# A change to a kernel

A Trainium2 kernel in Tile. Each change is traced through the code before it is run; then its result is given, and at the end why.

## The inputs

From the reference program:

~~~python
D_MODEL = 1024
BATCH = 1
SEQ = 512
DEPTH = 1
HEAD_DIM = 64
Q_BLOCK = 128
A_HEADS = 4
A_PATTERNS = ((128, 1), (512, 4), (2048, 16))
A_GROUPS = 3
A_WIDTH = A_HEADS * HEAD_DIM
B_HEADS = 4
B_WIDTH = B_HEADS * HEAD_DIM
IDX_HEADS = 4
IDX_DIM = 64
TOPK_MAX = 256
C_HEADS = 4
C_WIDTH = C_HEADS * HEAD_DIM
C_LORA_W = 32
C_LORA_A = 32
C_LORA_G = 64
C_LORA_V = 16
C_IN = 3 * C_WIDTH + C_LORA_W + C_LORA_A + C_LORA_G
C_GN_EPS = 64e-5
D_HEADS = 4
D_INNER = D_HEADS * HEAD_DIM
D_GROUPS = 2
D_STATE = 64
D_CONV = 4
D_CHUNK = 128
D_XBC = D_INNER + 2 * D_GROUPS * D_STATE
D_NORM_EPS = 1e-5
N_BRANCH = 4
BRANCH_WIDTH = 256
N_EXPERT_GROUPS = 4
EXPERTS_PER_GROUP = 8
N_EXPERTS = N_EXPERT_GROUPS * EXPERTS_PER_GROUP
TOP_K_EXPERTS = 2
D_EXPERT = 512
MOE_BLOCK = 128
LN_EPS = 1e-5
DEEPNORM_ALPHA = (2 * DEPTH) ** 0.25
DEEPNORM_BETA = (8 * DEPTH) ** -0.25
IN_WIDTH = sum(size for _, size in IN_SEGMENTS)
_first_inputs = first_inputs
_narrow_inputs = first_inputs
def setup_inputs(seed=0):
    out = dict(first_inputs(seed))
    for name, value in second_inputs(seed + 1).items():
        if name != "x":
            out[name + "_2"] = value
    return out
def setup_inputs(seed=0):
    import zlib
    import numpy as np
    out = dict(_drawn_inputs(seed))
    spreads = {}
    factors = {'ctx_2': 8.0,
     'c_ctx_2': 5.579,
     'b_ada_2': 8.0,
     'g_attn_2': 8.0,
     'w_in_2': 3.884,
     'g_qa_2': 8.0,
     'w_uq_2': 8.0,
     'g_kva_2': 8.0,
     'w_ukv_2': 6.491,
     'g_mla_q_2': 8.0,
     'g_mla_k_2': 8.0,
     'g_na_q_2': 8.0,
     'g_na_k_2': 8.0,
     'rpb_2': 8.0,
     'w_mla_o_2': 6.539,
     'w_na_o_2': 4.628,
     'w_out_2': 3.965,
     'g_mlp_2': 6.758}
    for name, (base, spread) in spreads.items():
        noise = np.random.default_rng([zlib.crc32(name.encode()), seed]).standard_normal(out[name].shape)
        drawn = base * np.exp(spread * noise) if base else spread * noise
        out[name] = jnp.asarray(drawn.astype(out[name].dtype))
    for name, factor in factors.items():
        out[name] = (out[name] * factor).astype(out[name].dtype)
    return out
~~~

## The kernel

This version passes the check below. Parts that the changes do not touch are left out, as marked.

~~~python
import math
from contextlib import ExitStack
import numpy as np
import concourse.bass as bass
import concourse.tile as tile
from concourse import mybir
F32 = mybir.dt.float32
F32R = mybir.dt.float32r
I32 = mybir.dt.int32
U32 = mybir.dt.uint32
AF = mybir.ActivationFunctionType
OP = mybir.AluOpType
AX = mybir.AxisListType
D = 1024
T = 512
# ... lines 16 to 19 left out
def ap_of(t, offset, dims):
    return bass.AP(tensor=t.tensor, offset=t.offset + offset, ap=[list(d) for d in dims])
def make_consts():
# ... lines 23 to 47 left out
    t = np.arange(T)
    c["reset"] = np.broadcast_to((t % 64 != 0).astype(np.float32), (P, T)).copy()
# ... lines 50 to 76 left out
def pack_pv(I):
    col = lambda v: np.asarray(v).reshape(-1, 128).T
# ... lines 79 to 87 left out
def pack_pv2(I):
    out = []
    for l in range(2):
        col = lambda n: np.asarray(I[n])[l].reshape(-1, 128).T
# ... lines 92 to 96 left out
def pack_rope_gains(I):
    out = []
    for l in range(2):
        row = []
        for n in ("g_mla_q_2", "g_mla_k_2"):
            g = np.asarray(I[n])[l][64:96]
            row += [g, g[_SWAP]]
        out.append(np.concatenate(row))
# ... lines 105 to 121 left out
def rope_tables():
    f = (np.float32(10000.0) ** (-np.arange(8, dtype=np.float32) / np.float32(8))).astype(np.float32)
    p = np.arange(T).reshape(4, 128)
    ar = (p % 8).astype(np.float32)[:, :, None] * f
    ac = (p // 8).astype(np.float32)[:, :, None] * f
    C = np.concatenate([np.cos(ar), np.cos(ar), np.cos(ac), np.cos(ac)], 2)
# ... lines 128 to 133 stand in the diff
        nc = self.nc
        self.uid = 0
# ... lines 136 to 144 left out
        self.pp = es.enter_context(self.tc.tile_pool(name=self.nm("ps"), bufs=1, space=bass.MemoryType.PSUM))
    def nm(self, s):
        self.uid += 1
        return f"{s}_{self.uid}"
    def ps(self, tag="mm", shape=(128, 512)):
        b = self.ps_bufs[tag]
        return self.pp.tile(list(shape), F32, name=self.nm("p" + tag), tag=tag, bufs=b)
    def mm(self, out, lhsT, rhs, start, stop):
        self.nc.tensor.matmul(out, lhsT, rhs, start=start, stop=stop)
    def load_w(self, src2d, n0, n, kc=None, k0=0):
        if kc is None:
            kc = src2d.shape[0] // 128
        raw = self.wp.tile([128, kc, n], F32, name=self.nm("wr"), tag="wr", bufs=self.wr_bufs)
        self.nc.sync.dma_start(raw, src2d[k0:k0 + kc * 128, n0:n0 + n].rearrange("(c p) n -> p c n", p=128))
        return raw
    def split_w(self, raw, eng="sv"):
        kc, n = raw.shape[1], raw.shape[2]
        hi = self.wp.tile([128, kc, n], F32R, name=self.nm("wh"), tag="wh", bufs=self.wh_bufs)
        lo = self.wp.tile([128, kc, n], F32R, name=self.nm("wl"), tag="wl", bufs=self.wh_bufs)
# ... lines 164 to 169 left out
    def weights(self, src2d, n0, n, kc=None, k0=0):
        return self.split_w(self.load_w(src2d, n0, n, kc, k0))
# ... lines 172 to 178 left out
    def form_b(self, out, w, c0, m, x, kcs, tok):
        n = len(kcs)
        for i, k in enumerate(kcs):
            self.mm3(out, (w[0][:, i, c0:c0 + m], w[1][:, i, c0:c0 + m]),
                     (x[0][:, k, tok], x[1][:, k, tok]), i == 0, i == n - 1)
    def form_a(self, out, x, kcs, tok, w, c0, m):
        n = len(kcs)
        for i, k in enumerate(kcs):
# ... lines 187 to 191 left out
    def t512(self, dt=F32, shape=(128, 512)):
        return self.tpool.tile(list(shape), dt, name=self.nm("t"), tag="t512", bufs=self.t_bufs)
    def t1024(self, shape=(128, 1024), dt=F32):
        return self.tpool.tile(list(shape), dt, name=self.nm("t"), tag="t1024", bufs=self.t2_bufs)
    def small(self, shape, dt=F32, bufs=6):
        w = int(np.prod(shape[1:]))
        tag = "s8" if w <= 8 else "s32" if w <= 32 else "s128"
        return self.tpool.tile(list(shape), dt, name=self.nm("s"), tag=tag, bufs={"s8": 24, "s32": 12, "s128": 6}[tag])
    def block1_load(self, bp):
        nc, A = self.nc, self.A
# ... lines 202 to 204 left out
        w = sum(n for _, n in _PV)
# ... lines 206 to 211 left out
    def block1_xt(self, bp):
        nc, A = self.nc, self.A
        xh = bp.tile([128, 8, T], F32R, name="xth")
        xl = bp.tile([128, 8, T], F32R, name="xtl")
        xn = [self.t1024() for _ in range(4)]
# ... lines 217 to 224 left out
        self.win = A["w_in"][0]
    def proj_b(self, w, c0, m=128):
        p = self.ps()
        self.form_b(p[:m], w, c0, m, self.x, range(8), slice(0, T))
        return p
    def branch_c(self, ob):
        nc, pv, b = self.nc, self.pv, self.b
        V, S = nc.vector, nc.scalar
        lw = self.bp.tile([128, 256], F32, name="lora_w")
        nc.sync.dma_start(lw[0:32], self.A["c_w2"][0])
        nc.sync.dma_start(lw[32:64], self.A["c_a2"][0])
        nc.sync.dma_start(lw[64:128], self.A["c_g2"][0])
        def mixed(w, c0, j):
            p = self.proj_b(w, c0)
            raw = self.t512()
            S.copy(raw, p)
            d = self.t512()
            V.tensor_sub(d[:, 1:], raw[:, :T - 1], raw[:, 1:])
            V.tensor_scalar(d[:, 0:1], raw[:, 0:1], -1.0, None, op0=OP.mult)
            o = self.t512()
            V.scalar_tensor_tensor(o, d, pv["mu"][:, j:j + 1], raw, op0=OP.mult, op1=OP.add)
            return o
# ... lines 247 to 252 stand in the diff
        S.activation(act[64:128], lor[64:128], AF.Sigmoid)
        rkv = [[None] * 3 for _ in range(2)]
        for s in range(3):
# ... lines 256 to 263 stand in the diff
        cs = slice(128 * p, 128 * p + 128)
        col = lambda n: pv[n][:, p:p + 1]
        t512 = self.t512
        ch = lambda t: t.rearrange("p (c l) -> p c l", l=64)
        pu = self.ps("at")
        self.mm(pu, lw[0:32, cs], act[0:32], True, True)
        sg = t512()
        S.activation(sg, pu, AF.Sigmoid, bias=col("w0"))
        pa = self.ps("at")
        self.mm(pa, lw[32:64, cs], act[32:64], True, True)
        a = t512()
        S.activation(a, pa, AF.Sigmoid, bias=col("a0"))
        cum = t512()
        V.tensor_tensor_scan(cum, b["reset"], sg, 0.0, op0=OP.mult, op1=OP.add)
        W = t512()
        S.activation(W, cum, AF.Exp, scale=-EM05)
        Wi = t512()
        S.activation(Wi, cum, AF.Exp, scale=EM05)
        V.tensor_sub(sg, cum, sg)
        Wp = t512()
        S.activation(Wp, sg, AF.Exp, scale=-EM05)
        wr = t512()
# ... lines 286 to 291 stand in the diff
        S.activation(sq, kkr, AF.Square)
        pn = self.ps("at")
# ... lines 294 to 302 left out
        V.scalar_tensor_tensor(km, km, 1.0, k, op0=OP.add, op1=OP.mult)
# ... lines 304 to 308 left out
        Bh, Kh, BW, KW = t512(), t512(), t512(), t512()
        V.tensor_mul(Bh, bb, Wi)
# ... lines 311 to 316 stand in the diff
        self.mm(pb, b["blk1"], rkk, True, True)
        bonus = t512()
        V.tensor_mul(bonus, pb, v)
        units = [(h, c) for c in range(8) for h in range(2)]
        hs = lambda h: slice(64 * h, 64 * h + 64)
        t864 = lambda: ch(t512())
        p864 = lambda: ch(self.ps("at"))
# ... lines 324 to 336 left out
                p_ = self.ps("at").rearrange("p (c x) -> p c x", x=128)
# ... lines 338 to 343 left out
        def prod(lhsT, rhs):
            p_ = p864()
# ... lines 346 to 352 stand in the diff
        GT, RB = GB[:, :, 0:64], GB[:, :, 64:128]
        T1, TT = t864(), t864()
        V.tensor_tensor(T1, pg, u8(b["lev1n"]), op=OP.mult)
        V.tensor_tensor(T1, T1, u8(b["id64"]), op=OP.add)
# ... lines 357 to 365 stand in the diff
                T2 = t864()
                V.tensor_add(T2, T1, E)
                T1 = T2
# ... lines 369 to 374 stand in the diff
            p_ = self.ps("at").rearrange("p (c x) -> p c x", x=128)
            for c in range(4 * half, 4 * half + 4):
                for h in range(2):
# ... lines 378 to 383 stand in the diff
        V.tensor_tensor(PT, u8(b["id64"]), ch(W)[:, :, 63:64].to_broadcast([128, 8, 64]), op=OP.mult)
        V.tensor_tensor(PT, PT, prod(M1, BWn), op=OP.add)
# ... lines 386 to 388 left out
            self.mm(ph[hs(h), c], KWn[hs(h), c], Vn[hs(h), c], False, True)
        H = t864()
# ... lines 391 to 396 stand in the diff
            sn = self.small([128, 64])
            V.tensor_add(sn, pc, H[:, c])
            St.append(sn)
        py = p864()
        for h, c in units:
            if c:
# ... lines 403 to 408 stand in the diff
        self.mm(pm, b["blk1"], Y, True, True)
        V.scalar_tensor_tensor(Y, pm, -1.0 / 64, Y, op0=OP.mult, op1=OP.add)
        sq = t512()
        S.activation(sq, Y, AF.Square)
        pvr = self.ps("at")
        self.mm(pvr, b["blk1"], sq, True, True)
        rs = t512()
        S.activation(rs, pvr, AF.Sqrt, scale=1.0 / 64, bias=self.eps[64e-5])
# ... lines 417 to 420 left out
        pg2 = self.ps("at")
        self.mm(pg2, lw[64:128, cs], act[64:128], True, True)
        V.tensor_tensor(Y, Y, pg2, op=OP.mult)
        ob(p, Y)
    def branch_d(self, ob):
        nc, pv, b = self.nc, self.pv, self.b
        V, S = nc.vector, nc.scalar
        t512 = self.t512
        sel = b["sel"].rearrange("p (a x) -> p a x", x=128)
        selh = b["selh"].rearrange("p (a x) -> p a x", x=128)
        w = self.weights(self.win, 5060, 4)
        pd = self.ps()
        self.form_b(pd[0:4], w, 0, 4, self.x, range(8), slice(0, T))
        dt = t512()
        u, e, q = t512(), t512(), t512()
        R = slice(0, 4)
        V.tensor_scalar(u[R], pd[R], pv["dtb"][R], None, op0=OP.add)
        V.tensor_scalar(e[R], u[R], -1.0, None, op0=OP.mult)
        V.tensor_tensor(e[R], u[R], e[R], op=OP.min)
        S.activation(e[R], e[R], AF.Exp)
        V.tensor_scalar(q[R], e[R], 1.0, None, op0=OP.add)
        S.activation(dt[R], q[R], AF.Ln)
        V.tensor_scalar(q[R], q[R], 1.0, None, op0=OP.subtract)
        z = t512()
        V.tensor_scalar(z[R], q[R], 0.0, None, op0=OP.is_equal)
# ... lines 446 to 450 left out
        V.scalar_tensor_tensor(dt[R], u[R], 0.0, q[R], op0=OP.max, op1=OP.add)
# ... lines 452 to 454 left out
        cs = t512()
        V.tensor_scalar(u[R], dt[R], al[R], None, op0=OP.mult)
# ... lines 457 to 462 stand in the diff
        tok = self.small([128, 4, 3, 4])
        pt = self.ps("tr")
        for c in range(4):
            for i, src in enumerate((dt, cs, ce)):
# ... lines 467 to 470 left out
        def conv(w, c0, j):
            p = self.proj_b(w, c0)
# ... lines 473 to 476 left out
            for k in (2, 1, 0):
                s = 3 - k
                V.scalar_tensor_tensor(o[:, s:], raw[:, :T - s], pv["cw"][:, 4 * k + j:4 * k + j + 1], o[:, s:],
                                       op0=OP.mult, op1=OP.add)
            r = t512()
            S.activation(r, o, AF.Silu)
            return r
# ... lines 484 to 490 stand in the diff
            p = self.proj_b(w, 128 * g)
            z_ = t512()
# ... lines 493 to 503 left out
        for g in range(2):
            xd, xe = t512(), t512()
            p = nat(xT[g])
            V.tensor_tensor(hv(xd), hv(p), tok[:, :, 0, 2 * g:2 * g + 2][:, :, :, None].to_broadcast([128, 4, 2, 64]), op=OP.mult)
# ... lines 508 to 513 stand in the diff
            G = slice(64 * g, 64 * g + 64)
            for c in range(4):
                k = slice(128 * c, 128 * c + 128)
# ... lines 517 to 521 left out
        for h in range(4):
            p = self.ps("at")
            self.mm(p, selh[R, h], cs[R], True, True)
            d = t512()
            v3 = lambda t: t.rearrange("p (c l) -> p c l", c=4)
            V.tensor_tensor(v3(d), v3(p), tok[:, :, 1, h:h + 1].to_broadcast([128, 4, 128]), op=OP.subtract)
            V.tensor_scalar(d, d, 0.0, None, op0=OP.min)
            V.tensor_tensor(v3(d), v3(d), b["triu"][:, None, :].to_broadcast([128, 4, 128]), op=OP.add)
# ... lines 530 to 535 stand in the diff
            self.mm(p, sel[R, a], cs[R], True, True)
            e_ = t512()
            S.activation(e_, p, AF.Exp)
# ... lines 539 to 543 left out
        for c in range(3):
            k = slice(128 * c, 128 * c + 128)
            p = self.ps("tr", (128, 128))
            for g in range(2):
                G = slice(64 * g, 64 * g + 64)
# ... lines 549 to 552 left out
            else:
                for a in range(2):
                    V.scalar_tensor_tensor(n[:, 64 * a:64 * a + 64], st[-1][:, 64 * a:64 * a + 64],
                                           Ed[a][:, 128 * c + 127:128 * c + 128], p[:, 64 * a:64 * a + 64],
# ... lines 557 to 562 stand in the diff
                k = slice(128 * c, 128 * c + 128)
                for a in range(2):
                    o_ = slice(64 * a, 64 * a + 64)
# ... lines 566 to 574 left out
            pm = self.ps("at")
# ... lines 576 to 580 left out
            ob(g, y)
# ... lines 582 to 589 left out
    def attend(self, P, heads, nk, vals, out, q):
        kt = nk // 128
        per = 4 // kt
        for i0 in range(0, len(heads), per):
            hh = heads[i0:i0 + per]
            pt = self.ps("tr")
            for i, h in enumerate(hh):
# ... lines 597 to 602 left out
            for i, h in enumerate(hh):
# ... lines 604 to 607 left out
    def branch_a(self, ob):
        nc, b = self.nc, self.b
        V, S = nc.vector, nc.scalar
        sel = b["sel"].rearrange("p (a x) -> p a x", x=128)
        O, NM, L = [], [], []
        R = slice(0, 4)
        for g in range(3):
            qk = []
            for s in range(2):
                w = self.weights(self.win, 768 * s + 256 * g, 256)
                ts = []
                for p in range(2):
                    ps = self.proj_b(w, 128 * p)
                    t = self.t512()
                    if g == 0:
                        S.copy(t, ps)
                    else:
# ... lines 625 to 630 stand in the diff
            Vn = self.values_a(w, tiles)
# ... lines 632 to 637 stand in the diff
                sb = self.t1024((128, 4, 256))[:, :, :nk]
                q = slice(128 * n, 128 * n + 128)
                for par in range(2):
                    hs = slice(64 * par, 64 * par + 64)
                    ps = self.ps("at").rearrange("p (a x) -> p a x", a=2)[:, :, :nk]
# ... lines 643 to 650 left out
                po = self.ps("at").rearrange("p (a x) -> p a x", a=4)
# ... lines 652 to 665 left out
        V.tensor_tensor(lo[R], NM[0][R], NM[1][R], op=OP.min)
        V.tensor_tensor(lo[R], lo[R], NM[2][R], op=OP.min)
# ... lines 668 to 677 left out
        for p in range(2):
            for g in range(3):
                ps = self.ps("at")
# ... lines 681 to 684 left out
            ob(p, O[0][p])
    def branch_b(self, ob):
        nc, b = self.nc, self.b
        V, S = nc.vector, nc.scalar
        iq = []
        w = self.weights(self.win, 3072, 256)
        for p in range(2):
# ... lines 692 to 697 stand in the diff
        nc.sync.dma_start(raw[:, :, 64:132], src)
        w = self.split_w(raw)
        ik = self.t512()
        S.copy(ik, self.proj_b(w, 0))
        iw = self.small([128, 4, 4])
        pw = self.ps("tr").rearrange("p (a x) -> p a x", a=4)
        for n in range(4):
            self.form_a(pw[:, n, 0:4], self.x, range(8), slice(128 * n, 128 * n + 128), w, 128, 4)
        V.tensor_copy(iw, pw[:, :, 0:4])
        qk = []
        for s in range(2):
            w = self.weights(self.win, 2304 + 256 * s, 256)
            ts = []
            for p in range(2):
                t = self.t512()
# ... lines 713 to 723 stand in the diff
            bias = self.t512()
            if n == 0:
                V.tensor_copy(bias[:, 0:128], b["tril"])
            else:
                sc = self.t512()
                for h in range(4):
                    hs = slice(64 * (h % 2), 64 * (h % 2) + 64)
                    ps = self.ps("at")
# ... lines 732 to 738 left out
                V.tensor_add(sc[:, diag], sc[:, diag], b["tril"])
                m8 = self.small([128, 8])
# ... lines 741 to 746 stand in the diff
            for h in range(4):
                hs = slice(64 * (h % 2), 64 * (h % 2) + 64)
                ps = self.ps("at")
# ... lines 750 to 759 left out
            po = self.ps("at").rearrange("p (a x) -> p a x", a=4)
# ... lines 761 to 763 left out
        for p in range(2):
            ob(p, out[p])
    def row_bcast(self, pool, src, n, name):
# ... lines 767 to 791 stand in the diff
        for i in range(2):
            V.bn_stats(st[:, i], x[:, 512 * i:512 * i + 512])
# ... lines 794 to 799 left out
        V.tensor_scalar(out, x, rs, nm, op0=OP.mult, op1=OP.add)
        V.tensor_mul(out, out, g)
        V.tensor_add(out, out, b)
    def out_ln1(self, mh, ml, x1d, x1):
        nc, A = self.nc, self.A
        V = nc.vector
        xs = [self.t1024() for _ in range(4)]
        for t in range(4):
            nc.sync.dma_start(xs[t], A["x"][0, t * 128:(t + 1) * 128, :])
        for jj in range(4):
            w = self.weights(A["w_out"][0], 256 * jj, 256)
            for t in range(0, 4, 2):
                p = self.ps().rearrange("p (a x) -> p a x", a=2)
                for i in range(2):
                    self.form_a(p[:, i], (mh, ml), range(8), slice(128 * (t + i), 128 * (t + i) + 128), w, 0, 256)
                    cs = slice(256 * jj, 256 * jj + 256)
                    V.scalar_tensor_tensor(xs[t + i][:, cs], xs[t + i][:, cs], ALPHA, p[:, i], op0=OP.mult, op1=OP.add)
        g = self.t1024()
        nc.sync.dma_start(g, ap_of(A["ln1_g"], 0, [[0, 128], [1, D]]))
        b = self.t1024()
        nc.sync.dma_start(b, ap_of(A["ln1_b"], 0, [[0, 128], [1, D]]))
# ... lines 821 to 823 left out
    def routing(self, rp, x1, rt):
        nc, A = self.nc, self.A
        V, S = nc.vector, nc.scalar
        tl = lambda shape, name, dt=F32: rp.tile(list(shape), dt, name=name)
        iota = self.c["iota"]
        wr = tl([128, 8, 36], "rw")
# ... lines 830 to 832 left out
        nc.sync.dma_start(br[:, 0:4], ap_of(A["r_group_b"], 0, [[0, 128], [1, 4]]))
        nc.sync.dma_start(br[:, 4:36], ap_of(A["r_expert_b"], 0, [[0, 128], [1, 32]]))
        lg = tl([128, 4, 36], "lg")
        pl = self.ps("at").rearrange("p (a x) -> p a x", a=4)
# ... lines 837 to 881 left out
        V.tensor_tensor(r4, r4, den.to_broadcast([128, 4, 2]), op=OP.mult)
        ek = tl([128, 4, 2], "ek")
        V.scalar_tensor_tensor(ek, gi[:, :, 0:1].to_broadcast([128, 4, 2]), 8.0, ei[:, :, 0:2], op0=OP.mult, op1=OP.add)
        oh = tl([128, 2, 4, 32], "oh")
        for k in range(2):
            V.tensor_tensor(oh[:, k], iota[:, None, 0:32].to_broadcast([128, 4, 32]),
                            ek[:, :, k:k + 1].to_broadcast([128, 4, 32]), op=OP.is_equal)
        oa = tl([128, 4, 32], "oa")
        V.tensor_add(oa, oh[:, 0], oh[:, 1])
        pf = self.ps("at").rearrange("p (a x) -> p a x", a=4)
# ... lines 892 to 895 left out
        pc = self.ps("at")
# ... lines 897 to 900 left out
        for k in range(2):
            V.tensor_tensor(w[:, k], pf[:, :, 0:32], oh[:, k], op=OP.mult)
# ... lines 903 to 906 left out
        V.tensor_scalar(nov, cnt, 64.0, None, op0=OP.is_gt)
        V.tensor_scalar(dv, pos, 64.0, None, op0=OP.is_ge)
# ... lines 909 to 914 left out
        for k in range(2):
            V.tensor_tensor(w[:, k], ovs[:, None, :].to_broadcast([128, 4, 32]), oh[:, k], op=OP.mult)
# ... lines 917 to 919 left out
        V.tensor_scalar(isov, dv, 1.0, None, op0=OP.min)
        V.scalar_tensor_tensor(so, so, 31.0, dv, op0=OP.add, op1=OP.add)
        V.tensor_sub(so, so, ek)
        V.tensor_tensor(so, so, isov, op=OP.mult)
# ... lines 924 to 931 left out
        V.tensor_scalar(ge, dd, 0.0, None, op0=OP.is_ge)
        V.scalar_tensor_tensor(oc, dd, 1.0, ge, op0=OP.is_le, op1=OP.mult)
        V.tensor_tensor(dd, dd, oc, op=OP.mult)
        par, s128 = tl([128, 4, 2], "par"), tl([128, 4, 2], "s128")
        V.tensor_reduce(par, dd, axis=AX.X, op=OP.add)
        V.scalar_tensor_tensor(s128, par, 64.0, pm, op0=OP.mult, op1=OP.add)
# ... lines 938 to 954 left out
        pt, po = self.ps("at"), self.ps("at")
# ... lines 956 to 976 left out
        V.tensor_tensor(b1, bc(ovs), bi, op=OP.is_le)
        V.tensor_tensor(b2, bc(ov), bi, op=OP.is_gt)
# ... lines 979 to 985 left out
    def experts(self, mp, idx, io, ie, x1d, yd):
        nc, A, tc = self.nc, self.A, self.tc
        V, S = nc.vector, nc.scalar
# ... lines 989 to 995 left out
        def ffn(xg, es_, rows, to):
# ... lines 997 to 1004 left out
            for name in ("e_gate", "e_up"):
                p = self.ps()
                for h in range(2):
                    w = [wtile(name, e, h) for e in es_]
                    for k in range(4):
                        for i in range(n):
                            o = slice(64 * i, 64 * i + 64)
                            self.mm(p[o], xt[:, 4 * h + k, o], w[i][:, k], h == 0 and k == 0, h == 1 and k == 3)
                pgu.append(p)
            s = mp.tile([128, 512], F32, name=self.nm("sg"), tag="s2", bufs=4)
# ... lines 1015 to 1021 left out
            py = [self.ps("at") for _ in range(2)]
            for h in range(2):
                w = [wtile("e_down", e, h) for e in es_]
                for f in range(2):
                    for half in range(2):
                        for i in range(n):
                            o = slice(64 * i, 64 * i + 64)
                            self.mm(py[half][o], ht[:, 2 * h + f, o], w[i][:, f, 512 * half:512 * half + 512],
                                    h == 0 and f == 0, h == 1 and f == 1)
            y = mp.tile([128, D], F32, name=self.nm("y"), tag="x4", bufs=6)
            for half in range(2):
                V.tensor_copy(y[:rows, 512 * half:512 * half + 512], py[half][:rows])
            nc.gpsimd.indirect_dma_start(out=yd, out_offset=bass.IndirectOffsetOnAxis(ap=to, axis=0),
                                         in_=y[:rows], in_offset=None, bounds_check=2 * T - 1, oob_is_err=False)
        for i in range(16):
            xg = mp.tile([128, D], F32, name=self.nm("xg"), tag="x4", bufs=6)
# ... lines 1038 to 1040 left out
            yield
        tab, eid = tc.dram_tile([64, 2, 16], I32, name="ovtab"), tc.dram_tile([1, 16], I32, name="oveid")
# ... lines 1043 to 1045 left out
        with tc.For_i(0, nb, 1) as b:
# ... lines 1047 to 1051 left out
            xg = mp.tile([64, D], F32, name=self.nm("xg"), tag="x4", bufs=6)
# ... lines 1053 to 1055 left out
    def combine(self, mp, rt, x1d, yd, x2):
        nc, A = self.nc, self.A
        V = nc.vector
        tl = lambda w, dt=F32: mp.tile([128, w], dt, name=self.nm("cb"), tag="x4" if w == D else f"cb{w}", bufs=6 if w == D else 4)
        g, b = tl(D), tl(D)
        nc.sync.dma_start(g, ap_of(A["ln2_g"], 0, [[0, 128], [1, D]]))
        nc.sync.dma_start(b, ap_of(A["ln2_b"], 0, [[0, 128], [1, D]]))
        for m in range(4):
# ... lines 1064 to 1069 left out
            for k in range(2):
                y = tl(D)
# ... lines 1072 to 1074 left out
    def block2_load(self, gp):
        nc, A = self.nc, self.A
        w = sum(n for _, n in _PV2)
# ... lines 1078 to 1087 left out
        self.gtd = self.tc.dram_tile([2, 2, 2, D], F32, name="gtd")
# ... lines 1089 to 1091 left out
    def ada(self, l):
        nc, A = self.nc, self.A
        V, S = nc.vector, nc.scalar
        wa = A["w_ada_2"][l]
        cv = self.cvec.rearrange("p (k v) -> p k v", v=2)
        for part in (1, 0, 2, 4, 3, 5):
            p = self.ps()
            for h in range(4):
                w = self.load_w(wa, D * part, D, kc=2, k0=256 * h)
                for i in range(2):
# ... lines 1102 to 1114 stand in the diff
                    self.tp(pt[:, 2 * k:2 * k + 2], row[0:2, 128 * k:128 * k + 128])
                j = 2 * (part // 3) + (1 - part % 3)
                dst = self.modc[:, l, :, j].rearrange("p v k -> p k v")
                src = pt[:, 0:16].rearrange("p (k v) -> p k v", v=2)
                if part % 3 == 1:
                    g = self.pv2[l]["ga" if part < 3 else "gm"]
                    V.scalar_tensor_tensor(dst, src, 1.0, g[:, :, None].to_broadcast([128, 8, 2]), op0=OP.add, op1=OP.mult)
                else:
                    V.tensor_copy(dst, src)
            yield
# ... lines 1125 to 1129 left out
    def norm_mod(self, xs, a, sh):
        V, S = self.nc.vector, self.nc.scalar
        nt = len(xs)
        xn = []
        for x in xs:
            y, ss = self.t1024(), self.small([128, 1])
            S.activation(y, x, AF.Square, accum_out=ss)
            r = self.rstd([128, 1], ss, D)
# ... lines 1138 to 1153 left out
    def fb(self, w, c0, x, nt, kcs=range(8), m=128):
        p = self.ps()
        n = len(kcs)
        for i, k in enumerate(kcs):
# ... lines 1158 to 1160 left out
    def fa(self, out, x, t, w, c0, m, kcs=range(8)):
        n = len(kcs)
        s = slice(128 * t, 128 * t + 128)
        for i, k in enumerate(kcs):
            X = (x[0][k // 2][:, k % 2, s], x[1][k // 2][:, k % 2, s])
            self.mm3(out, X, (w[0][:, i, c0:c0 + m], w[1][:, i, c0:c0 + m]), i == 0, i == n - 1)
    def lora(self, l, col, nch, gain, h, nt):
        V, S = self.nc.vector, self.nc.scalar
        N = 128 * nt
        hi, lo, sq = [], [], []
        for jj in range(nch // 2):
            w = self.weights(self.w2in[l], col + 256 * jj, 256)
            hi.append(self.t1024((128, 2, N), F32R))
            lo.append(self.t1024((128, 2, N), F32R))
            for i in range(2):
                p = self.fb(w, 128 * i, h, nt)
                g = gain[:, 2 * jj + i:2 * jj + i + 1]
# ... lines 1178 to 1197 left out
    def mla_qkv(self, l, h, nt, ctx, want_q):
        nc, A, V, S = self.nc, self.A, self.nc.vector, self.nc.scalar
        pv = self.pv2[l]
        rg = self.small([128, 4, 32])
        nc.sync.dma_start(rg, ap_of(A["ropeg"][l], 0, [[0, 128], [1, 128]]))
        hv = lambda t: t[:, 0:768].rearrange("p (h x) -> p h x", h=8)
        sw = lambda ap: ap.rearrange("p h (a s x) -> p h a s x", a=2, s=2)
        def rope_tab(t, k):
            if ctx:
                return None
            cg, sg = self.small([128, 1, 32]), self.small([128, 1, 32])
            V.tensor_tensor(cg[:, 0], self.rope[:, t, 0], rg[:, 2 * k], op=OP.mult)
            V.tensor_tensor(sg[:, 0], self.rope[:, t, 1], rg[:, 2 * k + 1], op=OP.mult)
            return cg, sg
        def rope(dst, src, tab, k, n):
# ... lines 1213 to 1215 left out
            cg, sg = tab
            a, b = self.t512()[:, 0:32 * n].rearrange("p (h x) -> p h x", h=n), self.t512()[:, 0:32 * n].rearrange("p (h x) -> p h x", h=n)
            V.tensor_tensor(a, src, cg.to_broadcast([128, n, 32]), op=OP.mult)
            for i in range(2):
                V.tensor_tensor(sw(b)[:, :, :, i], sw(src)[:, :, :, 1 - i],
                                sw(sg)[:, :, :, i].to_broadcast([128, n, 2, 8]), op=OP.mult)
            V.tensor_add(dst, a, b)
        Q = None
        if want_q:
            cq, rq = self.lora(l, 2048, 6, pv["gqa"], h, nt)
            mq = [self.t1024() for _ in range(nt)]
            for jj in range(3):
                w = self.weights(A["w_uq_2"][l], 256 * jj, 256)
                for t in range(nt):
                    p = self.ps()
                    self.fa(p[:, 0:256], cq, t, w, 0, 256, range(6))
                    S.activation(mq[t][:, 256 * jj:256 * jj + 256], p[:, 0:256], AF.Copy, scale=rq[:, t:t + 1])
            Q = [self.t1024((96, 2, 128 * nt)) for _ in range(4)]
# ... lines 1234 to 1244 left out
        wr = self.weights(self.w2in[l], 3072, 32)
# ... lines 1246 to 1252 left out
        w = self.split_w(self.load_w(A["w_ukv_2"][l], 0, D))
        K = [self.t1024((96, 1024 // (128 * nt), 128 * nt)) for _ in range(8 * 128 * nt // 1024)]
        Vt = [self.t512() for _ in range(nt)]
# ... lines 1256 to 1279 left out
    def na_qkv(self, l, h, nt, want_q):
        A, V, S = self.A, self.nc.vector, self.nc.scalar
        pv = self.pv2[l]
        N = 128 * nt
        out = []
        for s, g in ((0, "nq"), (1, "nk")):
# ... lines 1286 to 1288 left out
            tiles = [self.t1024((128, 2, N)) for _ in range(2)]
            for jj in range(2):
                w = self.weights(self.w2in[l], 3104 + 512 * s + 256 * jj, 256)
                for t in range(nt):
# ... lines 1293 to 1301 left out
                    self.heads_t(lambda i: xn[:, 128 * i:128 * i + 128], pv[g],
                                 lambda i: tiles[jj][:, :, 128 * t:128 * t + 128], 0, 2, 2)
            out.append(tiles)
        Vt = [self.t512() for _ in range(nt)]
        for jj in range(2):
            w = self.weights(self.w2in[l], 3104 + 1024 + 256 * jj, 256)
            for t in range(nt):
                p = self.ps()[:, 0:256]
                self.fa(p, h, t, w, 0, 256)
                S.copy(Vt[t][:, 256 * jj:256 * jj + 256], p)
# ... lines 1312 to 1331 left out
        V, S = self.nc.vector, self.nc.scalar
        l = self.small([128, 1])
        V.tensor_scalar(m, m, -scale, None, op0=OP.mult)
        S.activation(P, src, AF.Exp, scale=scale, bias=m, accum_out=l)
        V.reciprocal(l, l)
        V.tensor_scalar(P, P, l, None, op0=OP.mult)
    def mla_attention(self, Q, keys, vals, nt):
        V, S = self.nc.vector, self.nc.scalar
        nk = sum(n for _, n in keys)
        y = [self.t1024((128, 2, 128 * nt)) for _ in range(2)]
        for pr in range(4):
            for t in range(nt):
                Ps = []
                for h in (2 * pr, 2 * pr + 1):
                    p = self.ps("s", (128, 1024))
                    o = 0
                    for tiles, n in keys:
                        per = 1024 // n
                        k0 = 0
                        while k0 < n:
# ... lines 1352 to 1364 left out
    def na_attention(self, l, Q, K, Vt, Vs, Kc, Vc):
        nc, A, V, S = self.nc, self.A, self.nc.vector, self.nc.scalar
        y = [self.t1024((128, 2, T)) for _ in range(2)]
        for pr in range(4):
# ... lines 1369 to 1373 left out
            for t in range(4):
                Ps = []
                w0 = _WSTART[t]
                for i in range(2):
                    hs = slice(64 * i, 64 * i + 64)
# ... lines 1379 to 1393 left out
    def na_dense(self, Q, K, Vt, nt):
        V, S = self.nc.vector, self.nc.scalar
        nk = 128 * nt
        y = [self.t1024((128, 2, nk)) for _ in range(2)]
        for pr in range(4):
            for t in range(nt):
                Ps = []
                for i in range(2):
                    hs = slice(64 * i, 64 * i + 64)
# ... lines 1403 to 1419 left out
    def gate_rows(self, l, which, v):
        g = self.t1024()
        self.nc.sync.dma_start(g, ap_of(self.gtd[l, which, v], 0, [[0, 128], [1, D]]))
        return g
    def merge2(self, l, h, ys, xs, v):
        A, V, S = self.A, self.nc.vector, self.nc.scalar
        nt = len(xs)
        N = 128 * nt
# ... lines 1428 to 1430 left out
        for jj in range(4):
            mh.append(self.t1024((128, 2, N), F32R))
            ml.append(self.t1024((128, 2, N), F32R))
            acc = [None, None]
            for b in range(2):
                wg = self.weights(self.w2in[l], D * b + 256 * jj, 256)
                wy = self.weights(wo[b], 256 * jj, 256)
                for i in range(2):
                    sg = self.t512()[:, 0:N]
                    S.activation(sg, self.fb(wg, 128 * i, h, nt), AF.Sigmoid)
                    p = self.fb(wy, 128 * i, Y[b], nt, range(4))
                    V.tensor_tensor(sg, sg, p, op=OP.mult)
                    if b == 0:
                        acc[i] = sg
                    else:
                        V.tensor_add(sg, sg, acc[i])
                        self.split(mh[-1][:, i], ml[-1][:, i], sg)
        gt = self.gate_rows(l, 0, v)
        for jj in range(4):
            w = self.weights(A["w_out_2"][l], 256 * jj, 256)
            cs = slice(256 * jj, 256 * jj + 256)
            for t in range(nt):
# ... lines 1453 to 1455 left out
                V.tensor_tensor(u, p, gt[:, cs], op=OP.mult)
                V.tensor_add(xs[t][:, cs], xs[t][:, cs], u)
    def mlp(self, l, h, xs, v):
        A, V, S = self.A, self.nc.vector, self.nc.scalar
        nt = len(xs)
        N = 128 * nt
        acc = [self.t1024() for _ in range(nt)]
        for kb in range(4):
            hh, hl = [], []
            for jj in range(4):
                w = self.weights(A["w_ff1_2"][l], D * kb + 256 * jj, 256)
# ... lines 1467 to 1474 left out
            for jj in range(4):
                w = self.weights(A["w_ff2_2"][l], 256 * jj, 256, kc=8, k0=D * kb)
                cs = slice(256 * jj, 256 * jj + 256)
                for t in range(nt):
                    p = self.ps()[:, 0:256]
                    self.fa(p, (hh, hl), t, w, 0, 256)
                    if kb == 0:
                        S.copy(acc[t][:, cs], p)
                    else:
                        V.tensor_tensor(acc[t][:, cs], acc[t][:, cs], p, op=OP.add)
        gt = self.gate_rows(l, 1, v)
        for t in range(nt):
            V.tensor_mul(acc[t], acc[t], gt)
            V.tensor_add(xs[t], xs[t], acc[t])
    def context(self, kvd):
        nc, A = self.nc, self.A
        xs = [self.t1024() for _ in range(2)]
# ... lines 1492 to 1541 left out
    def kv_dram(self):
        out = []
        for l in range(2):
            d = {}
            for k, p, w in (("K", 96, 1024), ("V", 128, 512), ("NK", 128, 512), ("NV", 128, 512)):
                d[k] = [self.tc.dram_tile([p, w], F32, name=f"kv{k}{l}{i}") for i in range(2)]
            out.append(d)
        return out
def build(tc, A, out):
    nc = tc.nc
    with ExitStack() as es:
        k = Kernel(tc, A, es)
        gp = es.enter_context(tc.tile_pool(name="gp", bufs=1))
        k.block2_load(gp)
        k.w2in = A["w_in_2"]
        x1d = tc.dram_tile([T, D], F32, name="x1d")
# ... lines 1558 to 1567 stand in the diff
            with tc.tile_pool(name="xp1", bufs=1) as xp:
                k.block1_load(k.bp)
# ... lines 1570 to 1582 stand in the diff
                for j in range(8):
                    k.split(mh[:, j], ml[:, j], acc[j])
                x1 = [k.t1024() for _ in range(4)]
                k.out_ln1(mh, ml, x1d, x1)
        with ExitStack() as ph:
# ... lines 1588 to 1592 left out
            x1 = [rp.tile([128, D], F32, name=f"x1_{t}") for t in range(4)]
# ... lines 1594 to 1596 left out
            for _ in k.experts(mp, idx, io, ie, x1d, yd):
                pass
            x2 = [mp.tile([128, D], F32, name=f"x2_{t}") for t in range(4)]
# ... lines 1600 to 1602 left out
        with ExitStack() as ph:
            k.psum(ph, mm=2, tr=2, s=2)
            rp = ph.enter_context(tc.tile_pool(name="rope", bufs=1))
            k.rope = rp.tile([128, 4, 2, 32], F32, name="rope")
            nc.sync.dma_start(k.rope, A["rope"])
# ... lines 1608 to 1616 stand in the diff
                nc.sync.dma_start(xs[t], x2d[128 * t:128 * t + 128, :])
            for l in range(2):
# ... lines 1619 to 1622 left out
_DIRECT = ["x", "w_in", "c_w2", "c_a2", "c_g2", "w_branch", "w_out", "ln1_g", "ln1_b", "r_group", "r_group_b", "r_expert",
           "r_expert_b", "e_gate", "e_up", "e_down", "ln2_g", "ln2_b", "ctx_2", "w_ada_2", "b_ada_2", "w_in_2", "w_uq_2",
# ... lines 1625 to 1627 left out
def kernel(**inputs):
    import concourse.bacc as _bacc
    from concourse.bass_utils import run_bass_kernel_spmd as _run
# ... lines 1631 to 1639 left out
    out = nc.dram_tensor("out_0_dram", (1, T, D), F32, kind="ExternalOutput").ap()
# ... lines 1641 to 1644 left out
~~~

## The check

Each version is built for the chip and then run in the instruction-level simulator with its race detector on. The run must end, and the outputs must be finite and agree with the reference within bounds. A version can fail by a data race, a semaphore race, a deadlock, NaN or inf, wrong values, a read of memory that it has not written, or a refusal by the build. The simulator fills memory that was never written with NaN and refuses most reads of bytes that still belong to an earlier tile. Tile gives a tile its slot at its first write; tiles of one tag take their slots in the order in which the code first writes them, while other ready work may be reordered; a deadlock over slots is found when the kernel is built.

## Change 1, to the kernel above

~~~diff
--- before.py
+++ after.py
@@ -128,6 +128,36 @@
     S = np.concatenate([-np.sin(ar), np.sin(ar), -np.sin(ac), np.sin(ac)], 2)
     return np.ascontiguousarray(np.stack([C, S], 2).transpose(1, 0, 2, 3).astype(np.float32))
 ROPE = rope_tables()
+def run(g):
+    try:
+        while True:
+            next(g)
+    except StopIteration as e:
+        return e.value
+def weave(main, fill, k):
+    owed = 0.0
+    while True:
+        try:
+            next(main)
+        except StopIteration as e:
+            return e.value
+        owed += k
+        while owed >= 1:
+            owed -= 1
+            next(fill, None)
+        yield
+def both(*gens):
+    gens = list(gens)
+    while gens:
+        for g in list(gens):
+            try:
+                next(g)
+            except StopIteration:
+                gens.remove(g)
+        yield
+def chain(*gens):
+    for g in gens:
+        yield from g
 class Kernel:
     def __init__(self, tc, A, es):
         self.tc, self.nc, self.A, self.es = tc, tc.nc, A, es
@@ -247,6 +277,7 @@
         base = 3396
         w = self.weights(self.win, base + 768, 128)
         lor = mixed(w, 0, 6)
+        yield
         act = self.t512()
         S.activation(act[0:32], lor[0:32], AF.Tanh)
         V.tensor_copy(act[32:64], lor[32:64])
@@ -256,8 +287,8 @@
             w = self.weights(self.win, base + 256 * s, 256)
             for p in range(2):
                 rkv[p][s] = mixed(w, 128 * p, 2 * s + p)
-        for p in range(2):
-            self.branch_c_pair(p, *rkv[p], act, lw, ob)
+            yield
+        yield from both(*[self.branch_c_pair(p, *rkv[p], act, lw, ob) for p in range(2)])
     def branch_c_pair(self, p, r, k, v, act, lw, ob):
         nc, pv, b = self.nc, self.pv, self.b
         V, S = nc.vector, nc.scalar
@@ -286,6 +317,7 @@
         V.tensor_sub(ch(wr), ch(cum)[:, :, 63:64].to_broadcast([128, 8, 64]), ch(cum))
         Wr = t512()
         S.activation(Wr, wr, AF.Exp, scale=-EM05)
+        yield
         kkr = t512()
         V.tensor_scalar(kkr, k, col("kk"), None, op0=OP.mult)
         sq = t512()
@@ -311,6 +343,7 @@
         V.tensor_mul(Kh, km, Wi)
         V.tensor_mul(BW, bb, Wr)
         V.tensor_mul(KW, km, Wr)
+        yield
         rkk = t512()
         V.scalar_tensor_tensor(rkk, r, col("rk"), km, op0=OP.mult, op1=OP.mult)
         pb = self.ps("at")
@@ -346,7 +379,9 @@
             for h, c in units:
                 self.mm(p_[hs(h), c], lhsT[hs(h), c], rhs[hs(h), c], True, True)
             return p_
+        yield
         GB, AK = ab(Bh), ab(Kh)
+        yield
         pg = prod(AR[:, 0], ch(Bh))
         u8 = lambda ap: ap[:, None, :].to_broadcast([128, 8, 64])
         lev = b["lev"].rearrange("p (a x) -> p a x", x=64)
@@ -357,9 +392,11 @@
         V.tensor_tensor(TT, GT, u8(lev[:, 0]), op=OP.mult)
         V.tensor_tensor(TT, TT, u8(b["id64"]), op=OP.add)
         for l in range(1, 6):
+            yield
             NT, P1 = t864(), t864()
             V.tensor_tensor(NT, GT, u8(lev[:, l]), op=OP.mult)
             S.copy(P1, prod(NT, T1))
+            yield
             ET = prod(P1, TT)
             if l < 5:
                 E = prod(TT, P1)
@@ -369,6 +406,7 @@
             TT2 = t864()
             V.tensor_add(TT2, TT, ET)
             TT = TT2
+        yield
         S.copy(X[:, :, 1, :], prod(AK[:, :, 0:64], Vn))
         M = self.t1024((128, 8, 128))
         for half in range(2):
@@ -378,6 +416,7 @@
                     self.mm(p_[hs(h), c - 4 * half], TT[hs(h), c], X[hs(h), c].rearrange("p a x -> p (a x)"), True, True)
             S.copy(M[:, 4 * half:4 * half + 4], p_)
         M1, M2 = M[:, :, 0:64], M[:, :, 64:128]
+        yield
         Q = t864()
         V.tensor_tensor(Q, prod(M1, RB), AR[:, 1], op=OP.add)
         PT = t864()
@@ -391,6 +430,7 @@
         S.copy(H, ph)
         St = [None, H[:, 0]]
         for c in range(1, 7):
+            yield
             pc = self.ps("tr", (128, 64))
             for h in range(2):
                 self.mm(pc[hs(h)], PT[hs(h), c], St[c][hs(h)], True, True)
@@ -403,6 +443,7 @@
                 self.mm(py[hs(h), c], St[c][hs(h)], Q[hs(h), c], True, False)
             self.mm(py[hs(h), c], M2[hs(h), c], RB[hs(h), c], c == 0, False)
             self.mm(py[hs(h), c], Vn[hs(h), c], AK[hs(h), c, 64:128], False, True)
+        yield
         Y = t512()
         S.copy(ch(Y), py)
         pm = self.ps("at")
@@ -457,6 +498,7 @@
         for c in range(4):
             k = slice(128 * c, 128 * c + 128)
             V.tensor_tensor_scan(cs[R, k], self.c["ones"][R], u[R, k], 0.0, op0=OP.mult, op1=OP.add)
+        yield
         ce = t512()
         c4 = lambda t: t[R].rearrange("p (c l) -> p c l", l=128)
         V.tensor_sub(c4(ce), c4(cs)[:, :, 127:128].to_broadcast([4, 4, 128]), c4(cs))
@@ -484,7 +526,9 @@
         w1 = self.weights(self.win, 4548, 256)
         w2 = self.weights(self.win, 4804, 256)
         xT = [conv(w1, 0, 0), conv(w1, 128, 1)]
+        yield
         bT, cT = conv(w2, 0, 2), conv(w2, 128, 3)
+        yield
         w = self.weights(self.win, 4292, 256)
         zs = []
         for g in range(2):
@@ -508,6 +552,7 @@
             V.tensor_tensor(hv(xe), hv(xd), dte[:, :, 2 * g:2 * g + 2][:, :, :, None].to_broadcast([128, 4, 2, 64]), op=OP.mult)
             Xd.append(xd)
             Xe.append(xe)
+        yield
         SC = []
         for g in range(2):
             p = self.ps("at")
@@ -530,6 +575,7 @@
             S.activation(d, d, AF.Exp)
             V.tensor_mul(d, d, SC[h // 2])
             MT.append(d)
+            yield
         Ct, Ed = [], []
         for a in range(2):
             p = self.ps("at")
@@ -557,6 +603,7 @@
                                            op0=OP.mult, op1=OP.add)
             st.append(n)
         for g in range(2):
+            yield
             G = slice(64 * g, 64 * g + 64)
             p, po = self.ps("at"), self.ps("at")
             for c in range(4):
@@ -625,6 +672,7 @@
                         S.copy(t.rearrange("p (r i) -> p i r", r=4), ps.rearrange("p (i r) -> p i r", r=4))
                     ts.append(t)
                 qk.append(ts)
+                yield
             qT, kT = qk
             w = self.weights(self.win, 1536 + 256 * g, 256)
             tiles = [slice(128 * i, 128 * i + 128) if g == 0 else slice(i, T, 4) for i in range(4)]
@@ -632,6 +680,7 @@
             og = [self.t512() for _ in range(2)]
             nm, l = self.t512(), self.t512()
             for n in range(4):
+                yield
                 k0 = max(0, n - 1) if g == 0 else n
                 nk = 128 * (n + 1 - k0)
                 mask = (b["tril"] if nk == 128 else b["band"]) if g == 0 else b["tril"] if g == 1 else b["res4"]
@@ -692,6 +741,7 @@
             t = self.t512()
             S.copy(t, self.proj_b(w, 128 * p))
             iq.append(t)
+        yield
         raw = self.wp.tile([128, 8, 132], F32, name=self.nm("wr"), tag="wr", bufs=self.wr_bufs)
         src = self.win[:, 3328:3396].rearrange("(c p) n -> p c n", p=128)
         nc.sync.dma_start(raw[:, :, 0:64], src[:, :, 0:64])
@@ -713,11 +763,13 @@
                 S.copy(t, self.proj_b(w, 128 * p))
                 ts.append(t)
             qk.append(ts)
+            yield
         qT, kT = qk
         w = self.weights(self.win, 2816, 256)
         Vn = self.values_a(w, [slice(128 * i, 128 * i + 128) for i in range(4)])
         out = [self.t512() for _ in range(2)]
         for n in range(4):
+            yield
             q = slice(128 * n, 128 * n + 128)
             nk = 128 * (n + 1)
             diag = slice(nk - 128, nk)
@@ -741,6 +793,8 @@
                 for i in range(16):
                     V.max(m8, sc[:, :nk])
                     V.match_replace(sc[:, :nk], m8, sc[:, :nk], MARK)
+                    if i % 4 == 3:
+                        yield
                 V.tensor_scalar(bias[:, :nk], sc[:, :nk], MARK, NEG, op0=OP.not_equal, op1=OP.mult)
             P = []
             ls, mx = self.small([128, 4]), self.small([128, 4])
@@ -767,25 +821,31 @@
         t = pool.tile([128, n], F32, name=name)
         self.nc.sync.dma_start(t, ap_of(src, 0, [[0, 128], [1, n]]))
         return t
-    def merge(self, o, n, acc, first):
+    def gates(self, n, gd):
+        for jj in range(4):
+            wg = self.weights(self.win, 5064 + D * n + 256 * jj, 256)
+            for h in range(2):
+                sg = self.t512()
+                self.nc.scalar.activation(sg, self.proj_b(wg, 128 * h), AF.Sigmoid)
+                self.nc.scalar.dma_start(gd[2 * jj + h], sg)
+                yield
+    def merge(self, o, n, gd, acc, first):
         nc = self.nc
-        V, S = nc.vector, nc.scalar
+        V = nc.vector
         oh, ol = self.t1024((128, 2, T), F32R), self.t1024((128, 2, T), F32R)
         self.split(oh, ol, o)
         wb = self.split_w(self.load_w(self.A["w_branch"][0, n], 0, D))
-        for jj in range(4):
-            wg = self.weights(self.win, 5064 + D * n + 256 * jj, 256)
-            for h in range(2):
-                j = 2 * jj + h
-                sg = self.t512()
-                S.activation(sg, self.proj_b(wg, 128 * h), AF.Sigmoid)
-                p = self.ps()
-                self.form_b(p, wb, 128 * j, 128, (oh, ol), range(2), slice(0, T))
-                if first:
-                    V.tensor_tensor(acc[j], sg, p, op=OP.mult)
-                else:
-                    V.tensor_tensor(sg, sg, p, op=OP.mult)
-                    V.tensor_add(acc[j], acc[j], sg)
+        for j in range(8):
+            sg = self.t512()
+            nc.sync.dma_start(sg, gd[j])
+            p = self.ps()
+            self.form_b(p, wb, 128 * j, 128, (oh, ol), range(2), slice(0, T))
+            if first:
+                V.tensor_tensor(acc[j], sg, p, op=OP.mult)
+            else:
+                V.tensor_tensor(sg, sg, p, op=OP.mult)
+                V.tensor_add(acc[j], acc[j], sg)
+        yield
     def layer_norm(self, x, g, b, out):
         V, S = self.nc.vector, self.nc.scalar
         st = self.small([128, 2, 6])
@@ -1102,13 +1162,15 @@
                     for q in range(4):
                         self.mm(p[32 * q:32 * q + 2, 0:256], cv[:, 2 * h + i], w[:, i, 256 * q:256 * q + 256],
                                 h == 0 and i == 0, h == 3 and i == 1)
-            row, ba = self.t1024(), self.t1024()
-            nc.sync.dma_start(ba[0:2], ap_of(A["b_ada_2"][l], D * part, [[0, 2], [1, D]]))
+                if h < 3:
+                    yield
+            row = self.t1024()
+            nc.sync.dma_start(row[0:2], ap_of(A["b_ada_2"][l], D * part, [[0, 2], [1, D]]))
             for q in range(4):
                 cs = slice(256 * q, 256 * q + 256)
-                V.tensor_tensor(row[0:2, cs], p[32 * q:32 * q + 2, 0:256], ba[0:2, cs], op=OP.add)
+                V.tensor_tensor(row[0:2, cs], row[0:2, cs], p[32 * q:32 * q + 2, 0:256], op=OP.add)
             if part in (2, 5):
-                nc.sync.dma_start(self.gtd[l, part // 3], row[0:2])
+                nc.gpsimd.dma_start(self.gtd[l, part // 3], row[0:2])
             else:
                 pt = self.ps("tr")
                 for k in range(8):
@@ -1558,10 +1620,11 @@
         x2d = tc.dram_tile([T, D], F32, name="x2d")
         yd = tc.dram_tile([2 * T, D], F32, name="yd")
         rt = tc.dram_tile([T, 2], F32, name="rt")
+        gd = [[tc.dram_tile([128, T], F32, name=f"gd{n}_{j}") for j in range(8)] for n in range(4)]
         kvd = k.kv_dram()
         with ExitStack() as ph:
             k.psum(ph, mm=3, tr=2, at=3)
-            k.wr_bufs, k.wh_bufs, k.t_bufs, k.t2_bufs = 3, 2, 24, 10
+            k.wr_bufs, k.wh_bufs, k.t_bufs, k.t2_bufs = 3, 2, 28, 11
             k.wp = ph.enter_context(tc.tile_pool(name="wp1", bufs=1))
             k.tpool = ph.enter_context(tc.tile_pool(name="tp1", bufs=1))
             k.bp = ph.enter_context(tc.tile_pool(name="bp1", bufs=1))
@@ -1570,13 +1633,14 @@
                 k.block1_xt(xp)
                 o = [k.t1024((128, 2, T)) for _ in range(4)]
                 ob = lambda n: lambda p, y: nc.vector.tensor_copy(o[n][:, p], y)
-                k.branch_c(ob(2))
-                k.branch_d(ob(3))
-                k.branch_b(ob(1))
-                k.branch_a(ob(0))
+                fill = chain(k.gates(2, gd[2]), k.gates(3, gd[3]), k.gates(1, gd[1]), k.gates(0, gd[0]), k.ada(0), k.ada(1))
                 acc = [k.t512() for _ in range(8)]
-                for i, n in enumerate((2, 3, 1, 0)):
-                    k.merge(o[n], n, acc, i == 0)
+                run(weave(k.branch_c(ob(2)), fill, 1.3))
+                run(weave(chain(k.branch_d(ob(3)), k.merge(o[2], 2, gd[2], acc, True), k.branch_b(ob(1)),
+                                k.merge(o[3], 3, gd[3], acc, False), k.branch_a(ob(0))), fill, 0.6))
+                run(fill)
+                run(k.merge(o[1], 1, gd[1], acc, False))
+                run(k.merge(o[0], 0, gd[0], acc, False))
             with tc.tile_pool(name="mp1", bufs=1) as mp:
                 mh = mp.tile([128, 8, T], F32R, name="mh")
                 ml = mp.tile([128, 8, T], F32R, name="ml")
@@ -1608,9 +1672,6 @@
             k.wr_bufs, k.wh_bufs, k.t_bufs, k.t2_bufs = 3, 2, 13, 28
             k.wp = ph.enter_context(tc.tile_pool(name="wp2", bufs=1))
             k.tpool = ph.enter_context(tc.tile_pool(name="tp2", bufs=1))
-            for l in range(2):
-                for _ in k.ada(l):
-                    pass
             k.context(kvd)
             xs = [k.t1024() for _ in range(4)]
             for t in range(4):
~~~

### Trace

1. Inventory.
 - Helpers `run`, `weave`, `both`, `chain`: no memory.
 - `branch_c`, `branch_c_pair`: yields; the two pairs now alternate over tags t512, t1024, s128, at, tr.
 - `branch_d`, `branch_a`, `branch_b`: yields only.
 - `gates`: wr, wh, mm, t512, and DRAM `gd`. `merge`: reloads `gd[j]`.
 - `ada`: moved to the first phase; bias goes into `row`; gtd store issued from gpsimd.
 - `build`: 32 DRAM tiles, t512 24 to 28, t1024 10 to 11, new order of work.

2. Helpers. `both` steps each live generator once per round. `weave` adds k after each main step, and `next(fill, None)` tolerates exhaustion. `branch_c` yields 1 + 3 times. A pair yields 23 times (4 before the levels, 10 in them, 2 after, 6 in the state loop, 1 before `Y = t512()`), so `both` yields 24 times. The total is 28 main steps, and 28 × 1.3 = 36.4 gives 36 fill steps. Every `merge` is driven by `run` or `chain`, so no body is lost.

3. Is `gd` written before it is read? Each `gates(n)` has 8 yields, so four take 32 fill steps, all within `branch_c`'s 36. `merge(o[2], ...)` comes after `branch_d`. Write `nc.scalar.dma_start(gd[2 * jj + h], sg)` and read `nc.sync.dma_start(sg, gd[j])` name the same index, j = 0 to 7. Issuing queues do not order DMAs (the Trainium skill's DMA page wants the completion semaphore waited on); these are tiles from `tc.dram_tile`, so the dependency is recorded and the wait generated. Shapes are both 128 × 512 F32, with no cast. No unwritten read.

4. Weight slots, wh bufs 2. `gates` holds `wg` over the yield between h = 0 and h = 1. In `branch_c` each main `w` is finished before its yield, so at most 1 + 1 pairs are live. `branch_d` holds `w1` and `w2` together, which with a `wg` would make three, but gates ended at fill step 32. From there fill is `ada`, which uses only `load_w` (wr), consumed before each yield. `w2` across a yield meets no third split. This closes by the step count.

5. PSUM. `ada` keeps `p = self.ps()` in mm over three yields, leaving 2 of 3 mm slots. Main's `proj_b`, conv and `merge` tiles are each evacuated before their segment ends, so they rotate through two. Accumulation in `p` has its own bank, with starts at partitions 32q in distinct quadrants, so no start clears another group's bits. In `branch_c_pair`, `py` crosses a yield: two pairs hold 2 of the 3 at slots; pair 0 resumes with `S.copy(ch(Y), py)` and needs pm, then pvr, then pg2, each releasing. This can proceed with one free slot.

6. s128 has 6 slots. `sn = self.small([128, 64])` has width 64, hence tag s128. One pair makes 6 (c = 1 to 6), all read later by `self.mm(py[hs(h), c], St[c][hs(h)], Q[hs(h), c], True, False)`. Alternating pairs make 12. After rounds c = 1, 2, 3 all six slots hold St[2], St[3], St[4] of both pairs. Round c = 4, pair 0 needs a seventh. Does that deadlock?
 In code order the py readers come after the last sn, so strictly in-order issue would block for ever.
 The rule orders only first writes of one tag; other ready work may move. The py matmuls for c = 0, 1, 2 need M2, RB, Vn, AK, Q, H and St[2], all produced before the state loop or in its first round. They need no later sn, and `units` has c in the outer position, so c = 2 precedes c = 3 in the tile.

7. Following that through the at tag: py0's first write comes after both pairs' ph, which are drained by `S.copy(H, ph)`, so py0 and py1 get slots. Pair 0's St[2] has readers pc at c = 2 (done) and py c = 2 (ready); both complete and the slot goes to sn c = 4 of pair 0. Pair 1 does the same. Then St[3] frees c = 5, and St[4] frees c = 6. The pc tiles in tr (2 slots) wait only on their sn to be released. There is no cycle in the data dependencies; it closes on legal reordering, with the scheduler's actual choice as the remaining exposure.

8. t512, 28 slots, `branch_c`. Shared: act + six rkv = 7. After the first segment each pair keeps a, W, Wi, Wp, Wr: 17 in all. In the second segment a pair reaches roughly 11 against 5 or 6 in the other: about 24, plus a gate sg. In the levels: W, bonus, three natural tiles, T1, TT, NT, P1, T2, TT2, about 11 each, 23 with act. Some of these lines are omitted, but the estimate fits.
 `acc` takes slots only at its first write, in `merge(o[2], ...)`, after `branch_d`; it then holds 8. `branch_a` in its third group holds 4 old og, 4 old nm/l, 4 qk, 2 og, 2 nm/l = 16 of the remaining 20, plus whatever the omitted `values_a` and `attend` use. `branch_b` has 2 iq, ik, 4 qk, 2 out, bias, sc = 11, plus four possible P tiles, within 20. No shown overflow.

9. t1024, 11 slots. The visible per-pair users are M and, by their shapes, probably AR, X, GB and AK: 5 each, 10 for two, plus o[2] = 11. The first `ada` part needs `row` at fill step 36, at the end of `branch_c`, when M and the others are being released. Removing `ba` halves ada's demand. It fits exactly.

10. `ada` operands. `row[0:2]` is written by the bias DMA, then `V.tensor_tensor(row[0:2, cs], row[0:2, cs], p[...])` has one PSUM input, the limit the Trainium skill's PSUM page gives for a VectorE instruction. The gtd store is plain F32, legal from gpsimd. `k.block2_load(gp)` precedes this phase and gp outlives it; the code filling `cvec` is omitted. `run(fill)` ends before the third phase reads modc and gtd.

11. Space. Growth is 4 × 2 KiB + 4 KiB = 12 KiB per partition. t512 56, t1024 44, wr 24, wh 32, x halves 32 make 188 KiB of about 208, before constants and small tiles. The constants are partly omitted, so the total cannot be formed; a refusal remains possible but unshown.

12. Weighing. The arithmetic keeps its operands: gates are the same sigmoids through F32 DRAM, and acc sums in the order 2, 3, 1, 0 as before. The riskiest new access is the seventh sn in a six-slot tag; `py`'s early matmuls close it, being ready without any later sn. Space and exact slot fits are the other exposures. The forecast is a pass, with a build-time deadlock over slots the likeliest failure.

Verdict before the run: it passes the check (chance of passing: 67 in 100).

### Result

The version passed the check.

## Why change 1 passed

A near version deadlocked:

~~~text
DeadlockException: Deadlock detected!
Tile t_864_5791 (needed by I-5792, InstTensorCopy from kernel.py::640) is waiting for a slot of tag 't512' of pool 'tp1' (bufs=24); all of that tag's slots are held by t_18_213, t_19_214, t_20_215, t_21_216, t_22_217, t_23_218, t_24_219, t_25_220, t_704_4830, t_705_4831, t_706_4832, t_707_4833, t_776_5286, t_777_5287, t_778_5288, t_779_5289, t_824_5501, t_826_5528, t_833_5572, t_835_5599, t_842_5708, t_843_5709, t_844_5710, t_845_5711.
Tile pmm_908_6050 (needed by I-6053, InstMatmult from kernel.py::174) is waiting for a slot of tag 'mm' of pool 'ps_1' (bufs=3); all of that tag's slots are held by pmm_827_5530, pmm_895_5945, pmm_901_5993.
[cut]
~~~

From that version to this one:

~~~diff
--- before.py
+++ after.py
@@ -147,4 +147,13 @@
             next(fill, None)
         yield
+def both(*gens):
+    gens = list(gens)
+    while gens:
+        for g in list(gens):
+            try:
+                next(g)
+            except StopIteration:
+                gens.remove(g)
+        yield
 def chain(*gens):
     for g in gens:
@@ -280,5 +289,5 @@
                 rkv[p][s] = mixed(w, 128 * p, 2 * s + p)
             yield
-        yield from weave(self.branch_c_pair(0, *rkv[0], act, lw, ob), self.branch_c_pair(1, *rkv[1], act, lw, ob), 1)
+        yield from both(*[self.branch_c_pair(p, *rkv[p], act, lw, ob) for p in range(2)])
     def branch_c_pair(self, p, r, k, v, act, lw, ob):
         nc, pv, b = self.nc, self.pv, self.b
@@ -1616,5 +1625,5 @@
         with ExitStack() as ph:
             k.psum(ph, mm=3, tr=2, at=3)
-            k.wr_bufs, k.wh_bufs, k.t_bufs, k.t2_bufs = 3, 2, 24, 13
+            k.wr_bufs, k.wh_bufs, k.t_bufs, k.t2_bufs = 3, 2, 28, 11
             k.wp = ph.enter_context(tc.tile_pool(name="wp1", bufs=1))
             k.tpool = ph.enter_context(tc.tile_pool(name="tp1", bufs=1))
~~~

The near version ran out of slots in tag t512, by the reading of the holders below while `branch_a` runs its third group. The chain in `build` now puts `k.merge(o[2], 2, gd[2], acc, True)` before `k.branch_a(ob(0))`, so the eight `acc` tiles are live throughout that branch; in the kernel before the change they were first written after every branch.

`branch_a` itself then holds `og`, `nm`, `l` of groups 0 and 1 (4 + 4), the four `qk` tiles of group 2, and its `og`, `nm`, `l` (4): 16. With `acc` that is 24.

The near version had 24 buffers, and its message lists 24 holders. From the order of their names, t_18 to t_25 are likely `acc`; t_704 to t_707, t_776 to t_779 and t_842 to t_845 the three `og`/`nm`/`l` sets; t_824, t_826, t_833 and t_835 the `qk` tiles. The copy that needs t_864 finds nothing free. The blocked mm tile is likely a consequence; the message is cut.

The assignment `k.wr_bufs, k.wh_bufs, k.t_bufs, k.t2_bufs = 3, 2, 28, 11` leaves four slots for temporaries. The rule comes from the message: a tile waits while all slots of its tag are held.

On a chip. No chip run of this version is shown, and a pass in the simulator leaves that open.

The trace in hindsight. The forecast was right. Step 8 decided it: 16 tiles in the third group of `branch_a` plus 8 of `acc`, 24 of 28. The near run lists 24 holders that fit this sum, and shows that 24 buffers are too few. Step 12 named the seventh `sn` as the riskiest access, while the near run broke at t512, a risk that step 8 counted but closed only up to the left-out temporaries. Steps 8 and 9 lean on left-out lines: the temporaries of `values_a` and `attend`, the natural tiles, and the tags of AR, X, GB and AK. The pass settles, for the checker, the doubts about the `sn` order, the exact t1024 fit and the space total.

To carry over. When a reordering makes accumulator tiles live during a branch that used to run before their first write, add them to that branch's peak in the same tag and compare with the tag's buffer count, leaving room for its temporaries.
